# A change to a kernel

A Trainium2 kernel in Tile. Each change is traced through the code before it is run; then its result is given, and at the end why.

## The inputs

From the reference program:

~~~python
D_MODEL = 1024
BATCH = 1
SEQ = 512
DEPTH = 1
EPS = 1e-6
A_HEAD_DIM = 64
A_HEADS_PER_GROUP = 4
A_GROUPS = ((128, 1), (512, 4), (2048, 16))
A_HEADS = A_HEADS_PER_GROUP * len(A_GROUPS)
A_WIDTH = A_HEADS * A_HEAD_DIM
A_OUT = A_HEADS_PER_GROUP * A_HEAD_DIM
A_ROT_DIM = A_HEAD_DIM // 4
A_ROPE_THETA = 500000.0
B_HEADS = 8
B_NOPE = 64
B_ROPE = 32
B_QK = B_NOPE + B_ROPE
B_V = 64
B_Q_RANK = 512
B_KV_RANK = 256
B_ROPE_THETA = 10000.0
B_BLOCK = 128
B_OUT = B_HEADS * B_V
D_FF = 4 * D_MODEL
IN_A = 3 * A_WIDTH
IN_B = B_Q_RANK + B_KV_RANK + B_ROPE
IN_G = 2 * D_MODEL
IN_TOTAL = IN_A + IN_B + IN_G
CHUNK = 64
Q_BLOCK = 128
NEG_BIG = -1e30
EXP_CLIP = 60.0
D_MIX = D_MODEL
N_MIXERS = 4
GROUP_W = D_MIX // N_MIXERS
S5_CH = 16
S5_GROUPS = GROUP_W // S5_CH
S5_STATE = 64
S5_DT_MIN = 1e-3
S5_DT_MAX = 1e-1
HG_HEADS = 4
HG_DH = GROUP_W // HG_HEADS
FOX_HEADS = 4
FOX_DH = GROUP_W // FOX_HEADS
ML_HEADS = 4
ML_DH = GROUP_W // ML_HEADS
ML_CONV = 4
F32 = jnp.float32
def setup_inputs(seed=0):
    out = dict(first_inputs(seed))
    for name, value in second_inputs(seed + 1).items():
        if name != "x":
            out[name + "_2"] = value
    return out
def setup_inputs(seed=0):
    import zlib
    import numpy as np
    out = dict(_drawn_inputs(seed))
    spreads = {}
    factors = {'b_gate': 7.981,
     's5_lambda_re_2': 64.0,
     's5_c_re_2': 2.726,
     'mix_gain_2': 5.301,
     'ln_mix_pre_2': 3.481,
     'ln_mix_post_2': 4.694,
     'ln_ffn_pre_2': 4.369,
     'ln_ffn_post_2': 22.994,
     's5_b_re_2': 2.791,
     's5_b_im_2': 2.947,
     's5_c_im_2': 5.696}
    for name, (base, spread) in spreads.items():
        noise = np.random.default_rng([zlib.crc32(name.encode()), seed]).standard_normal(out[name].shape)
        drawn = base * np.exp(spread * noise) if base else spread * noise
        out[name] = jnp.asarray(drawn.astype(out[name].dtype))
    for name, factor in factors.items():
        out[name] = (out[name] * factor).astype(out[name].dtype)
    return out
~~~

## The kernel

This version passes the check below. Parts that the changes do not touch are left out, as marked.

~~~python
import math
from contextlib import ExitStack, contextmanager
import numpy as np
import concourse.bass as bass
import concourse.tile as tile
from concourse import mybir
from concourse._compat import with_exitstack
F32 = mybir.dt.float32
F32R = mybir.dt.float32r
BF16 = mybir.dt.bfloat16
U32 = mybir.dt.uint32
I32 = mybir.dt.int32
AF = mybir.ActivationFunctionType
OP = mybir.AluOpType
AX = mybir.AxisListType
D = 1024
T = 512
KD = D // 128
# ... lines 19 to 25 stand in the diff
    u = {}
    qkv = {"q": 0, "k": 768, "v": 1536}
    def rows(k0, n):
        return [128 * (k0 + i) for i in range(n)]
    for g in range(3):
        for nm in ("q", "k", "v"):
            c = list(range(qkv[nm] + 256 * g, qkv[nm] + 256 * g + 256))
            if nm == "v" and g == 0:
                c += list(range(3072, 3104))
            for h, (k0, n) in enumerate(TMK[len(c)]):
                u[f"A{nm}{g}", h] = ("w_in", rows(k0, n), c)
    for m in range(6):
        u["Bz", m] = ("w_in", rows(0, 8), list(range(2304 + 128 * m, 2432 + 128 * m)))
    heads = lambda hs, w, c0, n: [w * h + c0 + i for h in hs for i in range(n)]
    u["uqr"] = ("mla_w_uq", rows(0, 4), heads(range(8), 96, 64, 32))
    u["uv"] = ("mla_w_ukv", rows(0, 2), heads(range(8), 128, 64, 64))
    for p in range(4):
        u["uq", p] = ("mla_w_uq", rows(0, 4), heads((2 * p, 2 * p + 1), 96, 0, 64))
        u["uk", p] = ("mla_w_ukv", rows(0, 2), heads((2 * p, 2 * p + 1), 128, 0, 64))
    for m in range(16):
        u["G", m] = ("w_in", rows(0, 8), list(range(3104 + 128 * m, 3232 + 128 * m)))
    for q in range(2):
        u["oa", q] = ("w_o_a", rows(0, 2), list(range(512 * q, 512 * q + 512)))
    for q in range(4):
        u["ob", q] = ("w_o_b", rows(0, 4), list(range(256 * q, 256 * q + 256)))
    def output(nm, w, ks):
        for f in range(2):
            for i in range(0, len(ks), 2):
                u[nm, f, i // 2] = (w, [128 * k for k in ks[i:i + 2]], list(range(512 * f, 512 * f + 512)))
# ... lines 55 to 61 stand in the diff
                    u[(nm, g), k] = (w, rows(k0 + k, 1), list(range(D)))
    output("out", "w_out", range(8))
    for m in range(32):
        u["ff1", m] = ("w_ff1", rows(0, 8), list(range(128 * m, 128 * m + 128)))
    grouped("ff2", "w_ff2", FF1)
    for nm, c0 in (("s5u", 0), ("hq", 256), ("hf", 512), ("fq", 1280), ("fk", 1536), ("mq", 2052), ("mk", 2308)):
        for m in range(2):
            u[nm, m] = ("w_in_2", rows(0, 8), list(range(c0 + 128 * m, c0 + 128 * m + 128)))
    for nm, c0 in (("hi", 768), ("hg", 1024), ("fv", 1792), ("mv", 2564), ("mo", 2820)):
        c = list(range(c0, c0 + 256))
        if nm == "hi":
            c += list(range(2048, 2052)) + list(range(3076, 3084))
        for h, (k0, n) in enumerate(TMK[len(c)]):
            u[nm, h] = ("w_in_2", rows(k0, n), c)
    output("out2", "w_out_2", (0, 1, 2, 3, 6, 7, 4, 5))
    for m in range(22):
        u["gate", m] = ("w_ffn_gate_2", rows(0, 8), list(range(128 * m, 128 * m + 128)))
        u["up", m] = ("w_ffn_up_2", rows(0, 8), list(range(128 * m, 128 * m + 128)))
    grouped("down", "w_ffn_down_2", FF2)
    return u
UNITS = _units()
UOFF = {}
_o = 0
for _k, (_w, _r, _c) in UNITS.items():
    UOFF[_k] = _o
    _o += 128 * len(_r) * len(_c)
WTOTAL = _o
# ... lines 89 to 96 left out
GV = ("norm_mix_post", "norm_mlp_post", "ln_mix_post_2", "ln_ffn_post_2")
def _rope(tok, theta, rot):
    half = rot // 2
    f = np.float32
    inv = f(theta) ** (-(np.arange(half, dtype=f) * f(2.0) / f(rot)))
# ... lines 102 to 141 left out
def pack(inp):
    inp = {k: np.asarray(v) for k, v in inp.items()}
    inp = {k: (v[0] if k.endswith("_2") else v) for k, v in inp.items()}
    wp = np.empty(WTOTAL, np.float32)
    for k, (w, r, c) in UNITS.items():
        a = inp[w]
        o = UOFF[k]
        n = 128 * len(r) * len(c)
        c0 = c[0]
        cs = slice(c0, c0 + len(c)) if c == list(range(c0, c0 + len(c))) else c
        blk = np.stack([a[i:i + 128][:, cs] for i in r], 1)
        wp[o:o + n] = blk.reshape(-1)
    pv = np.zeros((128, NPV), np.float32)
    for k, (o, n) in PV.items():
        pv[:, o:o + n] = inp[k].reshape(n, 128).T
    xT = np.ascontiguousarray(inp["x"].reshape(T, KD, 128).transpose(2, 1, 0))
# ... lines 158 to 163 left out
    def gn(a):
        return a.reshape((8, 2) + a.shape[1:]).transpose((1, 2, 0) + tuple(range(3, a.ndim + 1))).reshape(
# ... lines 166 to 173 left out
    put("d", np.ascontiguousarray(inp["s5_d_2"].reshape(8, 32).T))
# ... lines 175 to 177 left out
    return {"xT": xT, "xt": np.ascontiguousarray(inp["x"].reshape(T, D)), "gv": gv, "wp": wp, "pv": pv, "cst": np.ascontiguousarray(cst), "p2": p2, "hm": _hmasks()}
@with_exitstack
def program(ctx: ExitStack, tc: tile.TileContext, A, out):
    nc = tc.nc
    PE, ACT, DVE, POOL = nc.tensor, nc.scalar, nc.vector, nc.gpsimd
    GLOBAL = {"xs": 16, "h": 8, "g": 18}
    WB = (3, 5)
    HEAD = 5
    cp = ctx.enter_context(tc.tile_pool(name="cst", bufs=1))
    wpool = ctx.enter_context(tc.tile_pool(name="w", bufs=1))
    gpool = ctx.enter_context(tc.tile_pool(name="glob", bufs=1))
    psum = ctx.enter_context(tc.tile_pool(name="ps", bufs=1, space=bass.MemoryType.PSUM))
    dram = ctx.enter_context(tc.tile_pool(name="scr", bufs=1, space=bass.MemoryType.DRAM))
    class CTX:
        pass
    @contextmanager
    def phase(name, **bufs):
        with ExitStack() as st:
            CTX.bufs = bufs
            for a, n in (("cp", "c"), ("sp", "s"), ("up", "u")):
                setattr(CTX, a, st.enter_context(tc.tile_pool(name=f"{n}_{name}", bufs=1, reuse_waits="tile")))
            yield
    def u(nm="u", dt=F32, tag="u"):
        if tag in GLOBAL:
            return gpool.tile([128, 512], dt, name=nm, tag=tag, bufs=GLOBAL[tag])
        return CTX.up.tile([128, 512], dt, name=nm, tag=tag, bufs=CTX.bufs[tag])
    def acc():
        return psum.tile([128, 512], F32, name="acc", tag="acc", bufs=4)
    def mps():
        return psum.tile([128, 512], F32, name="mps", tag="mps", bufs=2)
    def ops():
        return psum.tile([128, 512], F32, name="ops", tag="ops", bufs=2)
    def small(n, nm="s", bufs=8, p=128):
        return CTX.sp.tile([p, n], F32, name=nm, tag=f"s{nm}", bufs=bufs)
# ... lines 212 to 224 left out
    def wload(keys, pieces=1, between=None, eng=DVE):
        tiles = []
        for key in keys:
            _, r, c = UNITS[key]
            n = len(r) * len(c)
            new = lambda nm, dt, bufs: wpool.tile([128, 1024], dt, name=nm, tag=nm, bufs=bufs)[:, 0:n]
# ... lines 231 to 251 left out
    def wrows(nm, n, eng=DVE):
        return ktiles([wload([(nm, h)], eng=eng)[0] for h in range(len(TMK[n]))], 0, n)
    def mm3(ps, w, x, first, last):
        PE.matmul(ps, lhsT=w[0], rhs=x[0], start=first, stop=False)
        PE.matmul(ps, lhsT=w[0], rhs=x[1], start=False, stop=False)
        PE.matmul(ps, lhsT=w[1], rhs=x[0], start=False, stop=last)
    def split(src, scale=None, tag="u", nm="sp"):
        hi, lo = u(nm + "h", F32R, tag=tag), u(nm + "l", F32R, tag=tag)
        if scale is None:
            ACT.copy(hi, src)
            DVE.tensor_tensor(lo, src, hi.bitcast(F32), op=OP.subtract)
        else:
            ACT.activation(hi, src, AF.Copy, scale=scale)
            DVE.scalar_tensor_tensor(lo, src, scale, hi.bitcast(F32), op0=OP.mult, op1=OP.subtract)
        return hi, lo
# ... lines 267 to 269 left out
    HALF = (slice(0, 256), slice(256, 512))
    def lin(ps, w, xs, ts=ALL, ks=None):
# ... lines 272 to 274 left out
    def lin_fm(xs, keys, eng=DVE):
        ps = acc()
# ... lines 277 to 299 left out
    def layer(ms, keys, xs, sink, first=0, carry=None):
# ... lines 301 to 303 left out
        if head:
            before, pre = carry
            A, B = head[:(len(head) + 1) // 2], head[(len(head) + 1) // 2:]
            half = lambda i: (ops if i in spare else acc)()[:, 0:256]
            spare = (3, 4, 8, 9)
            with in_order(mybir.EngineType.PE):
                ps, ws = {}, {}
                def run(ms, h, hooks):
                    for m in ms:
                        if m not in ws:
                            ws[m] = wtile(keys(m))
                        ps[m, h] = half(len(ps))
                    woven([mm(ps[m, h], ws[m], k, HALF[h]) for k in range(n) for m in ms], hooks)
                def sinks(ms, h):
                    for m in ms:
                        sink(m, ps[m, h], HALF[h])
                def rows(h, *ms):
                    if pre.R:
                        pre.spread(h)
                        for a in ms:
                            sinks(a, h)
                hooks = {1 + 4 * b: [f] for b, f in enumerate(pre.turns(before, 1))}
                run(A, 0, {})
                if not pre.R:
                    sinks(A, 0)
                run(B, 0, {7: [lambda: rows(0, A)], **hooks})
                sinks(B, 0)
                run(B, 1, {8: [lambda: rows(1)]})
                if not pre.R:
                    sinks(B, 1)
                run(A, 1, {})
                sinks(head if pre.R else A, 1)
        for m in body:
            sink(m, lin_fm(xs, keys(m)), ALL)
    def by_token(ps, xs, ws, j, ks, n):
        t = slice(128 * j, 128 * j + 128)
        return [lambda k=k: mm3(ps, (xs[k][0][:, t], xs[k][1][:, t]), ws[k], k == 0, k == n - 1) for k in ks]
    def output(nm, xs, post, nxt, ahead=None, late=None):
        n = len(xs)
        post.gains()
        with in_order(mybir.EngineType.PE):
            for f in range(2):
                if f == 0 and ahead is not None:
# ... lines 347 to 352 left out
                for j in range(4):
                    ps = pss[j] if pss else acc()
                    turn = {3 + b: [t] for b, t in enumerate(nxt.turns(post, 0))} if f and j == 3 else {}
                    woven(by_token(ps, xs, ws, j, ks, n), turn)
                    post.sink(j, f, ps)
                    if f:
                        post.done(j, nxt)
    class Fill:
        def __init__(self, lag=1):
            self.plan, self.later = [], [None] * lag
        def __call__(self, n=1):
            for _ in range(n):
                f = None
                while self.plan:
# ... lines 367 to 370 left out
                    self.plan.pop(0)
                self.later.append(f)
                f = self.later.pop(0)
                if f is not None:
                    f()
    def lin_tm(ps, xs, pick, w, c0, n):
        K = len(xs)
        for k in range(K):
            wh, wl = w[k]
            xh, xl = pick(xs[k][0]), pick(xs[k][1])
            mm3(ps, (xh, xl), (wh[:, c0:c0 + n], wl[:, c0:c0 + n]), k == 0, k == K - 1)
    class SumSq:
        def __init__(self):
            self.t, self.seen, self.extra = None, set(), {}
        def add(self, src, ts=ALL, eng=None, keep=False):
            if self.t is None:
                self.t = gpool.tile([128, 512], F32, name="ss", tag="ss", bufs=2)
            n = (ts.start, ts.stop)
            if n == (0, T):
                if not self.seen:
                    self.seen = {(h.start, h.stop) for h in HALF}
                    ACT.activation(self.t, src, AF.Square)
                else:
                    for h in HALF:
                        self.add(src[:, h], h, eng)
            elif n not in self.seen:
                self.seen.add(n)
                ACT.activation(self.t[:, ts], src, AF.Square)
            else:
                s = gpool.tile([128, 256], F32, name="sq", tag="sq", bufs=2)
                ACT.activation(s, src, AF.Square)
                if keep:
                    self.extra.setdefault(ts.start, []).append(s)
                else:
                    (eng or DVE).tensor_tensor(self.t[:, ts], self.t[:, ts], s, op=OP.add)
        def sums(self, picks=None, ts=ALL):
            ps = mps()
            if picks is None:
                parts = []
                for h in HALF:
                    if ts.start <= h.start < ts.stop:
                        for t in (0, 128):
                            parts.append([self.t[:, h.start + t:h.start + t + 128]] +
                                         [e[:, t:t + 128] for e in self.extra.get(h.start, ())])
            else:
                parts = [[p(self.t)] for p in picks]
            for i, p in enumerate(parts):
                for n, a in enumerate(p):
                    PE.matmul(ps[0:a.shape[1], i:i + 1], lhsT=a, rhs=ones[:, 0:1], start=(n == 0),
                              stop=(n == len(p) - 1))
            return ps[:, 0:len(parts)]
# ... lines 422 to 424 left out
    def rsq(dst, src, n, pre=None):
        each(rsq_steps(dst, src, n, pre))
    def rsq_steps(dst, src, n, pre=None):
        m, c = dst.shape
        w = cp.tile([128, 64], F32, name="rsq", tag="rsq", bufs=3)
        x, y, t, d = (w[0:m, 16 * i:16 * i + c] for i in range(4))
        if pre is None:
            DVE.tensor_scalar(x, src, 1.0 / n, EPS, op0=OP.mult, op1=OP.add)
        else:
            for i in range(c):
                DVE.tensor_scalar(x[:, i:i + 1], src[:, i:i + 1], pre[1][:, i:i + 1], EPS, op0=OP.mult, op1=OP.add)
        yield
        DVE.tensor_scalar(d.bitcast(I32), x.bitcast(I32), -0.5, 1597463007.0, op0=OP.mult, op1=OP.add)
        DVE.tensor_scalar(y, x, -0.5, None, op0=OP.mult)
        yield
        for last in (False, False, True):
            if c > 4:
                DVE.tensor_tensor(t, d, d, op=OP.mult)
                yield
                DVE.tensor_tensor(t, t, y, op=OP.mult)
            else:
                for i in range(c):
                    e = slice(i, i + 1)
                    DVE.scalar_tensor_tensor(t[:, e], d[:, e], y[:, e], d[:, e], op0=OP.mult, op1=OP.mult)
            if last and pre is not None:
                DVE.tensor_tensor(d, d, pre[0], op=OP.mult)
            yield
            DVE.scalar_tensor_tensor(dst if last else d, t, 1.5, d, op0=OP.add, op1=OP.mult)
            yield
    def spread(r, n=4):
        ps = mps()
        for i in range(n):
            PE.matmul(ps[:, 128 * i:128 * i + 128], lhsT=r[:, i:i + 1].to_broadcast([128, 128]), rhs=ident,
                      start=True, stop=True)
        return ps
    class Post:
        def __init__(self, gk, old, new, tag):
            self.gk, self.old, self.new, self.tag = gk, old, new, tag
            self.ys = [[u("y", tag="h") for _ in range(2)] for _ in range(4)]
            small_ = lambda nm, n: cp.tile([128, n], F32, name=nm, tag=nm, bufs=2)
# ... lines 465 to 470 stand in the diff
            self.pre = pre, p2
        def gains(self):
            self.g = [u("gain", tag=self.tag) for _ in range(2)]
            for f in range(2):
                o = D * GV.index(self.gk) + 512 * f
                nc.sync.dma_start(out=self.g[f], in_=A["gv"][:, o:o + 512])
        def part(self, g, j, f, ps):
            y = self.ys[j][f]
            if g == 0:
# ... lines 480 to 485 stand in the diff
                DVE.tensor_tensor(y, ps, y, op=OP.add)
            src = y if part else ps
            square(src, self.ms[:, 2 * j + f:2 * j + f + 1])
            DVE.tensor_tensor(y, src, self.g[f], op=OP.mult)
        def load(self, j):
            self.hs[j] = gpool.tile([128, D], F32, name="hr", tag="hr", bufs=2)
            nc.sync.dma_start(out=self.hs[j], in_=self.old[128 * j:128 * j + 128])
        def done(self, j, nxt):
            self.load(j)
            if nxt is None:
                js = {1: (0, 1), 2: (2,), 3: (3,)}.get(j, ())
            else:
                js = {1: (0, 1), 3: (2, 3)}.get(j, ())
            if js:
                c = slice(js[0], js[-1] + 1)
                rsq(self.r[:, c], both(self.ms, c), 1, self.pre and tuple(p[:, c] for p in self.pre))
            for i in js:
                for f in range(2):
                    y = self.ys[i][f]
                    DVE.scalar_tensor_tensor(y, y, self.r[:, i:i + 1], self.hs[i][:, 512 * f:512 * f + 512],
                                             op0=OP.mult, op1=OP.add)
                    nc.sync.dma_start(out=self.new[128 * i:128 * i + 128, 512 * f:512 * f + 512], in_=y)
    def square(src, dst):
        junk = gpool.tile([128, 512], F32, name="junk", tag="junk", bufs=1)
        ACT.activation(junk, src, AF.Square, scale=D ** -0.5, accum_out=dst)
    def both(ms, c):
        t = cp.tile([128, 4], F32, name="msum", tag="msum", bufs=3)[:, 0:c.stop - c.start]
# ... lines 513 to 515 left out
    class Pre:
        def __init__(self, gk):
            self.gk = gk
            self.xs = [(u("xh", F32R, tag="xs"), u("xl", F32R, tag="xs")) for _ in range(KD)]
            self.ms = cp.tile([128, 8], F32, name="mspre", tag="mspre", bufs=2)
            self.r = cp.tile([128, 4], F32, name=f"r_{gk}")
            self.R = None
        def turns(self, post, h):
            def piece(b):
                tp = mps()
                for k in (2 * b, 2 * b + 1):
                    for j in (0, 1):
                        o = 256 * (k % 2) + 128 * j
                        PE.transpose(tp[:, o:o + 128], post.ys[2 * h + j][k // 4][:, 128 * (k % 4):128 * (k % 4) + 128],
                                     ident)
                for k in (2 * b, 2 * b + 1):
                    hi, lo = (x[:, HALF[h]] for x in self.xs[k])
                    src, g = tp[:, 256 * (k % 2):256 * (k % 2) + 256], pvc(self.gk, k)
                    ACT.activation(hi, src, AF.Copy, scale=g)
                    DVE.scalar_tensor_tensor(lo, src, g, hi.bitcast(F32), op0=OP.mult, op1=OP.subtract)
                if b == 3:
                    for j in (2 * h, 2 * h + 1):
                        for f in range(2):
                            square(post.ys[j][f], self.ms[:, 2 * j + f:2 * j + f + 1])
# ... lines 540 to 542 left out
        def spread(self, h):
            c = slice(2 * h, 2 * h + 2)
            rsq(self.r[:, c], both(self.ms, c), 1)
            ACT.copy(self.R[:, HALF[h]], spread(self.r[:, c], 2)[:, 0:256])
    def rope(X, tab, rot, eng):
        m, h = X.shape[0:2]
        half = rot // 2
        t = small(256, "rope", 2)[0:m]
        t1 = t[:, 0:h * rot].rearrange("p (h r) -> p h r", h=h)
        t2 = t[:, h * rot:2 * h * rot].rearrange("p (h r) -> p h r", h=h)
        b = lambda a: a[:, None, :].to_broadcast([m, h, a.shape[1]])
        eng.tensor_tensor(t1, X, b(tab[:, 0:rot]), op=OP.mult)
        eng.tensor_tensor(t2[:, :, 0:half], X[:, :, half:rot], b(tab[:, rot:rot + half]), op=OP.mult)
        eng.tensor_tensor(t2[:, :, half:rot], X[:, :, 0:half], b(tab[:, rot + half:2 * rot]), op=OP.mult)
        eng.tensor_tensor(X, t1, t2, op=OP.add)
    def tokpick(j):
        return lambda a: a[:, 128 * j:128 * j + 128]
    def mix1(new):
        H = [u("H", tag="h") for _ in range(KD)]
        ropes = CTX.cp.tile([128, nm_ - nr], F32, name="ropes")
        maskb = CTX.cp.tile([128, 768], BF16, name="maskb")
# ... lines 564 to 566 left out
        xs = []
        def inputs(p):
            for k in range(2 * p + 1, min(2 * p + 3, KD)) if p >= 0 else (0,):
                nc.sync.dma_start(out=H[k], in_=A["xT"][:, k, :])
                xs.append(split(H[k], pvc("norm_mix_pre", k), tag="xs", nm="x"))
# ... lines 572 to 574 left out
        nc.sync.dma_start(out=cst, in_=A["cst"][:, 0:nr])
        nc.sync.dma_start(out=ropes, in_=A["cst"][:, nr:nm_])
        POOL.tensor_copy(identb, ident)
        with tc.issue_after(last(mybir.EngineType.Pool)):
            nc.gpsimd.dma_start(out=maskb, in_=A["cst"][:, nm_:nm_ + 768])
        zp = [acc() for _ in range(NZ)]
        for k in range(KD):
            for m in range(NZ):
                mm3(zp[m], ws[m][k], xs[k], k == 0, k == KD - 1)
        zs, ssz = [], [SumSq(), SumSq()]
        def zsink(m, ps):
            sc = pvc("mla_q_norm", m) if m < 4 else pvc("mla_kv_norm", m - 4)
            zs.append(split(ps, sc, nm="z", tag="z"))
            ssz[m // 4].add(ps)
        msx = CTX.cp.tile([128, 8], F32, name="msx")
        with tc.issue_after(last(mybir.EngineType.Activation)):
            for j in range(4):
                xj = gpool.tile([128, D], F32, name="hr", tag="hr", bufs=2)
                nc.sync.dma_start(out=xj, in_=A["xt"][128 * j:128 * j + 128])
# ... lines 594 to 599 left out
        r_tm = CTX.cp.tile([128, 4], F32, name="r_tm")
        rsq(r_tm, both(msx, slice(0, 4)), 1)
        RX = u("RX")
        ACT.copy(RX, spread(r_tm))
# ... lines 604 to 608 left out
        rho = CTX.cp.tile([128, 8], F32, name="rho")
# ... lines 610 to 619 left out
        for m in range(8):
# ... lines 621 to 624 left out
            pa, pb = acc(), acc()
# ... lines 626 to 630 left out
            POOL.tensor_tensor(ta, ta, tb, op=OP.add)
            mix.append(split(ta, 0.5, tag="g", nm="mx"))
        po = Post("norm_mix_post", A["xt"], new, "u")
        pre = Pre("norm_mlp_pre")
        output("out", mix, po, pre)
        return po, pre
    def mixers1(xs, zs, r_tm, rho, RX, rp, maskb):
# ... lines 638 to 642 left out
        def gather_v(g):
            V = QKV[g]["v"] = []
            for b in range(5 if g == 0 else 4):
# ... lines 646 to 651 left out
                if g == 0:
                    lo, hi = max(128 * b - 64, 0), min(128 * b + 64, T)
# ... lines 654 to 767 left out
        class ItemA:
            def __init__(self, g, j0, e):
                self.g, self.j0, self.e = g, j0, e
                self.step = 2 if g else 1
                self.js = range(j0, j0 + self.step)
                self.nb = len(self.blocks(j0))
                self.W = sum(x[1] for x in self.blocks(j0))
            def blocks(self, j):
                if self.g:
                    return [(128 * j, 128, j)]
                lo, hi = max(128 * j - 64, 0), min(128 * j + 192, T)
# ... lines 779 to 782 left out
            def products(self):
                g, j0, W, step = self.g, self.j0, self.W, self.step
# ... lines 785 to 794 left out
                for jj, j in enumerate(self.js):
                    k0 = self.blocks(j)[0][0]
# ... lines 797 to 806 left out
            def softmax(self):
                g, j0, e, W, step, Sv = self.g, self.j0, self.e, self.W, self.step, self.Sv
# ... lines 809 to 836 left out
            def out(self):
                g, jp, e = self.g, self.j0 // 2, self.e
                if (g, jp) not in pos:
                    pos[g, jp] = ops()
                po = pos[g, jp].rearrange("p (j h d) -> p j h d", j=2, h=4)
                PTv = self.view(self.PT, self.nb)
                for jj, j in enumerate(self.js):
                    for a in range(2):
                        h = 2 * a + e
                        for b, (c0, w, v) in enumerate(self.blocks(j)):
                            PE.matmul(po[:, j % 2, h], lhsT=PTv[0:w, jj, a, b],
                                      rhs=QKV[g]["v"][v][0:w, 64 * h:64 * h + 64], start=(b == 0),
                                      stop=(b == self.nb - 1))
                if e and self.js[-1] % 2:
                    (ACT.copy if jp else DVE.tensor_copy)(OG[g, jp], pos[g, jp])
        def weights_a():
            half_unit = lambda nm: gpool.tile([128, 256], F32, name=nm, tag="sq", bufs=2)
            sn, cw = half_unit("sn")[:, 0:192], half_unit("cw")
            s5_ = sn.rearrange("p (o i g e) -> p o i g e", o=2, i=4, g=3)
            for o, pat in enumerate(("(i p) e -> p i e", "(p i) e -> p i e")):
                for g in range(3):
                    nc.sync.dma_start(out=s5_[:, o, :, g], in_=scr[g].rearrange(pat, i=4))
            sv = sn.rearrange("p (x g e) -> p x g e", x=8, g=3)
            M = cw[:, 0:32].rearrange("p (x h) -> p x h", x=8)
            w, w2 = (cw[:, c:c + 96].rearrange("p (x g h) -> p x g h", x=8, g=3) for c in (32, 128))
            DVE.tensor_tensor(M, sv[:, :, 0, 0:4], sv[:, :, 1, 0:4], op=OP.min)
            DVE.tensor_tensor(M, M, sv[:, :, 2, 0:4], op=OP.min)
            for g in range(3):
                DVE.tensor_tensor(w[:, :, g], M, sv[:, :, g, 0:4], op=OP.subtract)
            ACT.activation(w, w, AF.Exp)
            DVE.tensor_tensor(w2, w, sv[:, :, :, 4:8], op=OP.mult)
# ... lines 868 to 872 left out
            for (g, jp), o in OG.items():
                x = 4 * (g > 0) + 2 * jp
                ov = o.rearrange("p (j h d) -> p j h d", j=2, h=4)
                POOL.tensor_tensor(ov, ov, w[:, x:x + 2, g, :, None].to_broadcast([128, 2, 4, 64]), op=OP.mult)
        OA = []
        def combine_a():
            for a in range(2):
                ps = acc()
                for g in range(3):
                    for j in range(4):
                        dst = ps[:, 128 * j:128 * j + 128] if g == 0 else ps[:, j:T:4]
                        PE.matmul(dst, lhsT=OG[g, j // 2][:, 256 * (j % 2) + 128 * a:256 * (j % 2) + 128 * a + 128],
                                  rhs=ident, start=(g == 0 and j == 0), stop=(g == 2 and j == 3))
                OA.append(split(ps, nm="oa", tag="g"))
        OB, rls, last_pt = [], {}, [None]
        zero = CTX.cp.tile([128, 1], BF16, name="zero")
        POOL.memset(zero, 0.0)
        class ItemB:
            def __init__(self, p, i, e):
                self.p, self.i, self.e = p, i, e
            def scores(self):
# ... lines 894 to 896 left out
                S = acc()
# ... lines 898 to 907 left out
            def turn(self):
# ... lines 909 to 911 left out
                (ACT.copy if self.e else DVE.tensor_copy)(self.PT, tp)
            def out(self):
# ... lines 914 to 917 left out
                if i == 0:
                    pos["b", p] = ops()
                    PE.matmul(pos["b", p], lhsT=identb, rhs=zero.to_broadcast([128, 512]), start=True, stop=False)
                po = pos["b", p]
                for kt in range(4):
                    for f, PT in enumerate((last_pt[0], self.PT)):
                        h = 2 * p + f
                        PE.matmul(po[64 * f:64 * f + 64, 128 * i:128 * i + 128],
                                  lhsT=VB[kt][:, 64 * h:64 * h + 64], rhs=PT[:, 128 * kt:128 * kt + 128],
                                  start=False, stop=(i == 3 and kt == 3))
                if i == 3:
                    OB.append(split(po, nm="ob", tag="h"))
        hb = CTX.cp.tile([128, 16], F32, name="hb")
        DVE.tensor_scalar(hb, pvc("b_gate", 0, 16), 0.5, None, op0=OP.mult)
        gates = {}
        def gate(m, tag):
            w, ps = wtile([("G", m)]), acc()
            lin(ps, w, xs, ks=range(0, 4))
            yield
# ... lines 937 to 940 left out
            yield
        def mixed(gens, picks):
            for g in picks:
                yield next(gens[g])
            for g in gens:
                yield from g
# ... lines 947 to 959 left out
        for n in range(len(items) + 4):
            if n < len(items):
# ... lines 962 to 969 left out
                elif n % 2 == 0:
                    items[n].scores(items[n + 1])
                fill(fills[n] if n < 16 else 1 if n % 8 in (1, 3) or n >= 40 and n % 2 else 0)
            if n == 24:
                combine_a()
            lag = 1 if n < 16 else 2
            while turned < len(items) and turned <= n - lag:
                items[turned].turn()
                turned += 1
            while outed < turned and outed <= n - lag - 1:
                items[outed].out()
                outed += 1
                if outed == 16:
                    weights_a()
        fill(2)
        fill.plan.extend(gate(m, "g") for m in order[14:16])
# ... lines 986 to 992 stand in the diff
            ms = list(range(n0, n0 + n))
            todo = [x for m in ms[lead:] for x in tiles(m)]
            layer(todo, lambda key: [key], xs, sink, first=0 if g else HEAD, carry=carry)
            lead = 1 if g + 1 < len(sizes) else 0
            layer([x for m in range(n0 + n, n0 + n + lead) for x in tiles(m)], lambda key: [key], xs, sink)
            if g < len(between):
                with ExitStack() as st:
# ... lines 1000 to 1005 stand in the diff
                    ws = ktiles([wload([((nm, g), f, i)])[0] for i in range(n // 2)], 0, 512)
                    for j in range(4):
                        ps = acc()
                        woven(by_token(ps, hs, ws, j, range(n), n), {})
                        post.part(g, j, f, ps)
            else:
                post.gains()
                wk = [wload([((nm, g), k)])[0] for k in range(n)]
                ws = [ktiles(wk, 512 * f, 512) for f in range(2)]
                with in_order(mybir.EngineType.PE):
                    for j in range(4):
                        pss = acc(), acc()
                        steps = [by_token(pss[f], hs, ws[f], j, range(n), n) for f in range(2)]
                        if nxt is None and j == 3:
                            woven(steps[0], {})
                            post.sink(j, 0, pss[0], True)
                            woven(steps[1], {})
                            post.sink(j, 1, pss[1], True)
                        else:
                            turn = {3 + b: [t] for b, t in enumerate(nxt.turns(post, 0))} if j == 3 else {}
                            woven([st for pair in zip(*steps) for st in pair], turn)
                            for f in range(2):
                                post.sink(j, f, pss[f], True)
                        post.done(j, nxt)
            n0 += n
    def ffn1(carry, old, new, s5):
        r2 = cp.tile([128, 4], F32, name="r2f")
        pre = carry[1]
        hid = {}
        def sink(key, ps, ts):
            m = key[1]
            if m not in hid:
                hid[m] = u("hidh", F32R, tag="hid"), u("hidl", F32R, tag="hid")
            hi, lo = (t[:, ts] for t in hid[m])
            a = u("relu")[:, ts]
            ACT.activation(a, ps, AF.Relu)
            ACT.activation(hi, a, AF.Square)
            POOL.tensor_tensor(a, a, a, op=OP.mult)
            DVE.tensor_tensor(lo, a, hi.bitcast(F32), op=OP.subtract)
        def stats():
            DVE.tensor_scalar(r2, both(pre.ms, slice(0, 4)), EPS, None, op0=OP.add)
            DVE.reciprocal(r2, r2)
            po.scaled(r2)
# ... lines 1049 to 1051 left out
        po = Post("norm_mlp_post", old, new, "hid")
        nxt = Pre("ln_mix_pre_2")
        groups(FF1, lambda m: [("ff1", m)], pre.xs, sink, carry, "ff2", hid, po, nxt,
               [lambda: (stats(), step(maps[0])()), step(*maps), step(maps[1]), s5.tables])
        return po, nxt
    def cmul(re, im, ar, ai, br, bi, t, eng=POOL):
        eng.tensor_tensor(t[0], ar, br, op=OP.mult)
        eng.tensor_tensor(t[1], ai, bi, op=OP.mult)
        eng.tensor_tensor(re, t[0], t[1], op=OP.subtract)
# ... lines 1061 to 1063 left out
    class S5:
        def scalars(self):
            n5 = P2OFF["gb"][0]
            self.p2 = p2 = CTX.cp.tile([128, n5], F32, name="p2")
            nc.scalar.dma_start(out=p2, in_=A["p2"][:, 0:n5])
# ... lines 1069 to 1071 left out
            sc = CTX.cp.tile([128, 32, 8], F32, name="s5s")
# ... lines 1073 to 1086 left out
            for q, dst in ((0.25, uph[0]), (0.0, uph[1])):
                DVE.tensor_scalar(w0, ang, 1.0 / (2 * math.pi), q, op0=OP.mult, op1=OP.add)
                DVE.tensor_scalar(w0, w0, MAGIC, None, op0=OP.add)
                DVE.tensor_scalar(w0, w0, MAGIC, None, op0=OP.subtract)
# ... lines 1091 to 1118 left out
            DVE.tensor_tensor(w0, w0, w1, op=OP.subtract)
            DVE.tensor_tensor(cf[1], w0, den, op=OP.mult)
            self.b3 = lambda a, hb=None: (a if hb is None else a[:, 4 * hb:4 * hb + 4])[:, :, None].to_broadcast(
                [128, 8 if hb is None else 4, 16])
# ... lines 1123 to 1133 left out
        def maps(self, hb):
            pw, tq, b3 = self.pw, self.tq, self.b3
            h4 = slice(4 * hb, 4 * hb + 4)
# ... lines 1137 to 1139 left out
            for t in VP + CP + [C0]:
                POOL.memset(t, 0.0)
            def pad(dst, i, src, neg=False):
                d = dst.rearrange("p (b i e q) -> p b i e q", b=4, i=4, e=2)
                for e in range(2):
                    r = slice(64 * e, 64 * e + 64)
                    POOL.tensor_scalar(d[r, :, i, e, :], src[r], -1.0 if neg else 1.0, 0.0, op0=OP.mult, op1=OP.add)
# ... lines 1147 to 1196 left out
        def tables(self):
# ... lines 1198 to 1207 left out
            ts = [u("s5u", tag="s5") for _ in range(2)]
# ... lines 1209 to 1218 left out
    def mix2(carry, old, new, s5):
# ... lines 1220 to 1235 left out
        pre = carry[1]
        pre.rows()
        xs, rt, RX = pre.xs, pre.r, pre.R
        first = {}
# ... lines 1240 to 1248 left out
        layer([(nm, m) for nm in ("s5u", "hf", "hq") for m in range(2)], lambda key: [key], xs, first_sink,
              first=HEAD, carry=carry)
        rh = CTX.cp.tile([128, 4], F32, name="rh2")
        DVE.tensor_scalar(rh, rt, 0.5, None, op0=OP.mult)
        with in_order(mybir.EngineType.PE):
            Y, NC, ahead = mixers2(xs, rt, rh, RX, first, s5, p2, pc, wglu, causal, hm, again)
        po, nxt = Post("ln_mix_post_2", old, new, "u"), Pre("ln_ffn_pre_2")
        output("out2", Y, po, nxt, ahead, lambda: NC.end(1))
        return po, nxt
    def mixers2(xs, rt, rh, RX, first, s5, p2, pc, wglu, causal, hm, again):
        def fm(nm, m, sink, eng=DVE):
# ... lines 1260 to 1265 left out
        def tm(nm, sink, n=256, eng=DVE):
# ... lines 1267 to 1278 left out
        def two(nm, tag="u"):
            ts = [u(nm, tag=tag), u(nm, tag=tag)]
# ... lines 1281 to 1352 left out
        def s5_end(r):
# ... lines 1354 to 1357 left out
            for m in range(2):
                DVE.tensor_tensor(ya[m], ya[m], RA, op=OP.mult)
                hi, lo = u("yah", F32R, tag="g"), u("yal", F32R, tag="g")
# ... lines 1361 to 1419 left out
        _, HV = two("hv", "g")
# ... lines 1421 to 1474 left out
        def conv(half, lst):
            def sink(m, ps):
# ... lines 1477 to 1500 left out
        def fox_sink(nm):
            r1, r2, sg, sc = {"fq": (64, 96, 1.0, 0.125), "fk": (96, 64, -1.0, 1.0)}[nm]
            def sink(m, ps):
# ... lines 1504 to 1523 left out
        def s256_scores():
            ts = {}
# ... lines 1526 to 1543 left out
        def s128_scores():
            ts = []
# ... lines 1546 to 1615 left out
        class Headnorm:
            def __init__(self, O, mul, extra, gi, nm):
                self.O, self.mul, self.extra, self.gi = O, mul, extra, gi
                self.res = [(u(nm + "h", F32R), u(nm + "l", F32R)) for _ in range(2)]
            def part(self, i):
                O = self.O[i]
# ... lines 1622 to 1626 left out
                if self.extra is not None:
                    sv = ssq.rearrange("p (j h) -> p j h", j=2)
# ... lines 1629 to 1634 left out
            def end(self, i):
# ... lines 1636 to 1640 left out
                for a in range(2):
                    g = pvc("mix_gain_2", self.gi + a)
                    hi, lo = (x[:, HALF[i]] for x in self.res[a])
# ... lines 1644 to 1652 left out
        def d_scores(h, ncm, blocks, ST):
            m, e = h // 2, h % 2
            rr = slice(64 * e, 64 * e + 64)
            for i in blocks:
                t0, n = 128 * i, T - 128 * i
# ... lines 1658 to 1724 left out
        with tc.issue_after(sets.ins):
# ... lines 1726 to 1729 left out
            parts = [coarse(m) for m in range(2)]
            next(parts[0])
            each(parts[0])
            next(parts[1])
            gates_log()
            with tc.issue_after(last(mybir.EngineType.DVE)):
                X1 = s5_in(1)
                each(parts[1])
# ... lines 1738 to 1755 left out
        po = [ops(), ops()]
        reg = lambda j, h: po[j // 2][:, 256 * (j % 2) + 64 * h:256 * (j % 2) + 64 * h + 64]
# ... lines 1758 to 1770 left out
        for li, L in enumerate((1, 2, 4, 8, 16, 32)):
# ... lines 1772 to 1778 left out
        HO, _ = two("ho", "h")
        for i in range(2):
            for j in (2 * i, 2 * i + 1):
                for h in range(4):
                    m, e = h // 2, h % 2
                    cd = slice(256 * m + 64 * j, 256 * m + 64 * j + 64)
# ... lines 1785 to 1787 left out
            (ACT.copy if i else DVE.tensor_copy)(HO[i], po[i])
# ... lines 1789 to 1791 left out
        MO, _ = two("mo")
        ST, dpo = {}, {}
        half = CTX.cp.tile([128, 4], F32, name="half")
        POOL.memset(half, 0.5)
        ncm = d_rows(0)
        fill(1)
        for n in range(5):
# ... lines 1799 to 1807 left out
            if n:
                if n % 2:
                    dpo = [ops(), ops()]
# ... lines 1811 to 1817 left out
        ND = Headnorm(MO, lambda o, i: DVE.scalar_tensor_tensor(o, SOt[i], 1.0, o, op0=OP.add, op1=OP.mult),
                      half, 6, "yd")
# ... lines 1820 to 1823 left out
        def out_ahead():
            ws, pss = ahead
            ws += ktiles([wload([("out2", 0, i)])[0] for i in range(4)], 0, 512)
            for j in range(4):
                pss.append(acc())
                for ks in ((0, 1, 2), (3, 4, 5)):
                    woven(by_token(pss[j], Y, ws, j, ks, 8), {})
                    yield
        items = [(i, h) for i in (0, 1, 3, 2) for h in range(4)]
        P, PT, cpo, cfl = {}, {}, {}, {}
        for n in range(len(items) + 4):
            if n < len(items):
                c_scores(*items[n], P, cfl)
            elif n == len(items):
# ... lines 1838 to 1856 left out
        while plan:
            fill(1)
        return Y, NC, ahead
    def ffn2(carry, old, new):
        pre = carry[1]
        pre.rows()
        R = pre.R
        hid, sil = {}, {}
        def sink(key, ps, ts):
            nm, m = key
            if nm == "gate":
                if m not in sil:
                    sil[m] = u("sil")
                a = sil[m][:, ts]
# ... lines 1871 to 1886 stand in the diff
    s5 = S5()
    with phase("f1", u=3, hid=14, s5=6):
# ... lines 1889 to 1895 stand in the diff
    from concourse.bass_utils import run_bass_kernel_spmd
    arrays = pack(inputs)
    nc = bacc.Bacc("TRN2", target_bir_lowering=False, num_devices=1)
    aps = {n: nc.dram_tensor(f"in_{n}_dram", a.shape, mybir.dt.from_np(a.dtype), kind="ExternalInput").ap()
           for n, a in arrays.items()}
    o = nc.dram_tensor("out_0_dram", (T, D), F32, kind="ExternalOutput").ap()
    with tile.TileContext(nc, schedule_with_timeline_sim=True) as tc:
        program(tc, aps, o)
    r = run_bass_kernel_spmd(nc, [{f"in_{n}_dram": a for n, a in arrays.items()}], core_ids=[0])
    got = r.results[0]["out_0_dram"]
    return np.ascontiguousarray(got.reshape(1, T, D))
~~~

## The check

Each version is built for the chip and then run in the instruction-level simulator with its race detector on. The run must end, and the outputs must be finite and agree with the reference within bounds. A version can fail by a data race, a semaphore race, a deadlock, NaN or inf, wrong values, a read of memory that it has not written, or a refusal by the build. The simulator fills memory that was never written with NaN and refuses most reads of bytes that still belong to an earlier tile. Tile gives a tile its slot at its first write; tiles of one tag take their slots in the order in which the code first writes them, while other ready work may be reordered; a deadlock over slots is found when the kernel is built. The race detector takes semaphore waits and drains, with what follows from them, as order. Queue order serves between TensorE's matmuls and transposes, except in the row-tile case below; on another engine it does not order a compute instruction's write after an earlier compute instruction's read, whatever the distance. It also counts as data races, when nothing orders them, two engines on one PSUM bank and 32-partition quadrant, reads included; two matmuls from different row tiles of one tiling mode into one bank and quadrant; and two Pool instructions in which different Q7 cores both read or both write the same 16 partitions, the cores being counted from each operand's start partition. A wait on an engine's compute instruction covers its earlier compute instructions. Most reads of SBUF or PSUM bytes last written under another tensor's name are refused, padding included.

## Change 1, to the kernel above

~~~diff
--- before.py
+++ after.py
@@ -19,7 +19,8 @@
 EPS = 1e-6
 NEG = -1e30
 FF1 = (6, 6, 6, 6, 4, 4)
-FF2 = (8, 6, 4, 4)
+FF2 = (4, 4, 4, 4, 6)
+SEVEN = ("down",)
 TMK = {256: ((0, 4), (4, 4)), 268: ((0, 3), (3, 3), (6, 2)), 288: ((0, 3), (3, 3), (6, 2)),
        384: ((0, 2), (2, 2)), 512: ((0, 2),)}
 def _units():
@@ -55,7 +56,12 @@
     def grouped(nm, w, sizes):
         for g, n in enumerate(sizes):
             k0 = sum(sizes[:g])
-            if g + 1 < len(sizes):
+            if g + 1 < len(sizes) and nm in SEVEN:
+                for r in range(2):
+                    for f in range(2):
+                        u[(nm, g), r, f] = (w, [128 * (k0 + r + 2 * i) for i in range(2)],
+                                            list(range(512 * f, 512 * f + 512)))
+            elif g + 1 < len(sizes):
                 output((nm, g), w, range(k0, k0 + n))
             else:
                 for k in range(n):
@@ -465,6 +471,7 @@
             self.ms, self.r = small_("mspost", 8), small_("rpost", 4)
             self.pre = None
             self.hs = {}
+            self.s1, self.s3, self.p7 = {}, {}, {}
         def scaled(self, pre):
             p2 = cp.tile([128, 4], F32, name="rpost2", tag="rpost2", bufs=2)
             DVE.tensor_tensor(p2, pre, pre, op=OP.mult)
@@ -480,6 +487,34 @@
                 ACT.copy(y, ps)
             else:
                 DVE.tensor_tensor(y, ps, y, op=OP.add)
+        def seven(self, g, i, j, ps):
+            (y11, y12), (y21, y22) = self.ys[j], self.ys[j + 2]
+            more = lambda y, s: POOL.tensor_tensor(y, y, s, op=OP.add)
+            plus = lambda d, s: DVE.tensor_tensor(d, ps, s, op=OP.add)
+            if i == 1:
+                s = self.s1[j] = u("sv", tag="g")
+                ACT.copy(s, ps)
+                if g:
+                    more(y11, s)
+            elif i == 2:
+                plus(y11, y11 if g else self.s1[j])
+            elif i == 7:
+                self.p7[j] = ps
+            elif i == 6:
+                v, w = self.s1[j] if g else y12, u("sw", tag="g")
+                plus(v, self.s1[j])
+                DVE.tensor_tensor(w, self.p7[j], v, op=OP.add)
+                self.s3[j] = w
+                if g:
+                    more(y12, v)
+                    more(y21, w)
+                    more(y22, w)
+            elif i == 4:
+                plus(y21, y21 if g else self.s3[j])
+            elif i == 5:
+                plus(y22, y22 if g else self.s3[j])
+            else:
+                plus(y12, y12)
         def sink(self, j, f, ps, part=False):
             y = self.ys[j][f]
             if part:
@@ -986,7 +1021,67 @@
         while fill.plan:
             fill()
         return gates, OA, OB
-    def groups(sizes, tiles, xs, sink, carry, nm, hid, post, nxt, between=()):
+    class Pairs:
+        def __init__(self):
+            self.a, self.n, self.first, self.ops = {}, {}, {}, {}
+        def add(self, m, a, ts):
+            self.a[m] = a
+            p = m // 2
+            self.n[p] = self.n.get(p, 0) + ts.stop - ts.start
+            if self.n[p] == 2 * T:
+                self.pair(p, self.a.pop(2 * p), self.a.pop(2 * p + 1))
+        def pair(self, p, a, b):
+            t0, t1 = HALF
+            x, y = u("sx"), u("sy")
+            POOL.tensor_tensor(x[:, t0], a[:, t1], b[:, t1], op=OP.add)
+            POOL.tensor_tensor(x[:, t1], x[:, t0], a[:, t0], op=OP.subtract)
+            POOL.tensor_tensor(y[:, t0], a[:, t0], a[:, t1], op=OP.subtract)
+            POOL.tensor_tensor(y[:, t1], b[:, t0], x[:, t1], op=OP.subtract)
+            if p % 2 == 0:
+                self.first[p // 2] = u("a0h", F32R, tag="g"), u("a0l", F32R, tag="g")
+            a0 = tuple(t[:, HALF[p % 2]] for t in self.first[p // 2])
+            ACT.copy(a0[0], a[:, t0])
+            DVE.tensor_tensor(a0[1], a[:, t0], a0[0].bitcast(F32), op=OP.subtract)
+            bs, xs, ys = (split(t, tag="g", nm="pr") for t in (b, x, y))
+            half = lambda s, t: tuple(v[:, t] for v in s)
+            self.ops[p] = {1: a0, 2: half(bs, t0), 4: half(bs, t1), 5: half(xs, t0), 6: half(xs, t1),
+                           7: half(ys, t0), 3: half(ys, t1)}
+    def seven(nm, g, pairs, post):
+        W = {}
+        for r, f in ((0, 0), (1, 0), (1, 1), (0, 1)):
+            W[r, f] = CTX.up.tile([128, 1024], F32, name="wq", tag="wq", bufs=4)
+            o = UOFF[(nm, g), r, f]
+            nc.sync.dma_start(out=W[r, f], in_=A["wp"][o:o + 128 * 1024].rearrange("(p n) -> p n", p=128))
+        A0, B0, B1, t = W[0, 0], W[1, 0], W[1, 1], W[0, 1]
+        def parts(raw):
+            hi, lo = (wpool.tile([128, 1024], F32R, name=n, tag=n, bufs=WB[1]) for n in ("whi", "wlo"))
+            ACT.copy(hi, raw)
+            DVE.tensor_tensor(lo, raw, hi.bitcast(F32), op=OP.subtract)
+            return [(hi[:, 512 * i:512 * i + 512], lo[:, 512 * i:512 * i + 512]) for i in range(2)]
+        def weights():
+            yield 1, parts(A0)
+            yield 2, parts(B0)
+            POOL.tensor_tensor(t, B1, t, op=OP.subtract)
+            yield 7, parts(t)
+            POOL.tensor_tensor(t, t, A0, op=OP.add)
+            yield 6, parts(t)
+            POOL.tensor_tensor(B0, B0, t, op=OP.subtract)
+            POOL.tensor_tensor(t, B1, t, op=OP.subtract)
+            yield 4, parts(B0)
+            yield 5, parts(t)
+            yield 3, parts(B1)
+        bank = {}
+        for i, w in weights():
+            for j in range(2):
+                if i in (7, 5):
+                    bank[j] = ops()
+                ps = bank[j] if i in (7, 5, 3) else acc()
+                for k in range(2):
+                    xh, xl = pairs.ops[2 * g + k][i]
+                    c = slice(128 * j, 128 * j + 128)
+                    mm3(ps, (xh[:, c], xl[:, c]), w[k], k == 0 and i != 3, k == 1)
+                post.seven(g, i, j, ps)
+    def groups(sizes, tiles, xs, sink, carry, nm, hid, post, nxt, between=(), pairs=None):
         n0 = 0
         lead = 0
         for g, n in enumerate(sizes):
@@ -1000,6 +1095,10 @@
                     for e in (mybir.EngineType.Pool, mybir.EngineType.DVE, mybir.EngineType.Activation):
                         st.enter_context(tc.issue_after(last(e)))
                     between[g]()
+            if g + 1 < len(sizes) and pairs is not None:
+                seven(nm, g, pairs, post)
+                n0 += n
+                continue
             hs = [hid[m] for m in ms]
             if g + 1 < len(sizes):
                 for f in range(2):
@@ -1871,16 +1970,19 @@
                 DVE.tensor_tensor(a, ps, R[:, ts], op=OP.mult)
                 ACT.activation(a, a, AF.Silu)
                 return
+            a = sil[m][:, ts]
+            DVE.tensor_tensor(a, a, ps, op=OP.mult)
+            if m < sum(FF2[:-1]):
+                pairs.add(m, sil[m], ts)
+                return
             if m not in hid:
                 hid[m] = u("hidh", F32R, tag="g"), u("hidl", F32R, tag="g")
             hi, lo = (t[:, ts] for t in hid[m])
-            a = sil[m][:, ts]
-            DVE.tensor_tensor(a, a, ps, op=OP.mult)
             ACT.copy(hi, a)
             DVE.tensor_tensor(lo, a, hi.bitcast(F32), op=OP.subtract)
-        po = Post("ln_ffn_post_2", old, new, "u")
+        po, pairs = Post("ln_ffn_post_2", old, new, "u"), Pairs()
         groups(FF2, lambda m: [("gate", m), ("up", m)], pre.xs, sink, carry, "down", hid, po, None,
-               [lambda: po.scaled(pre.r)])
+               [lambda: po.scaled(pre.r)], pairs)
     hd = [dram.tile([T, D], F32, name=f"hd{i}") for i in range(3)]
     with phase("m1", u=10, z=12):
         carry = mix1(hd[0])
@@ -1889,7 +1991,7 @@
         carry = ffn1(carry, hd[0], hd[1], s5)
     with phase("m2", u=20):
         carry = mix2(carry, hd[1], hd[2], s5)
-    with phase("f2", u=6):
+    with phase("f2", u=8):
         ffn2(carry, hd[2], out)
 def kernel(**inputs):
     import concourse.bacc as bacc
~~~

### Trace

1. Hunks in order.
- `FF2` becomes (4, 4, 4, 4, 6), and `SEVEN` is new.
- `grouped` packs non-last "down" groups as four [128, 1024] quarter units (r, f).
- `Post` gains `s1`, `s3`, `p7` and `seven`, which uses tag g for sv and sw and updates the `ys` tiles.
- `Pairs` makes sx and sy (tag u) and split operands (tag g).
- `seven(nm, g, pairs, post)` uses new tag wq (4 x 4 KiB), whi/wlo with `bufs=WB[1]`, and banks from acc and ops.
- `groups` routes non-last groups there.
- The `ffn2` sink feeds `pairs.add` for m < 16 and hid pairs for m = 16..21.
- Phase f2 has u=8.

2. Packing. Group g has k0 = 4g. Unit (r, f) holds rows 128*(4g+r) and 128*(4g+r+2), columns 512f to 512f+511. With two row blocks, n = 128*2*512 = 128*1024 elements, which equals the DMA's `o:o + 128 * 1024`. `parts` slices 512*i, so i=0 goes with hidden tile 4g+r (pair 2g) and i=1 with 4g+2+r (pair 2g+1). This matches `pairs.ops[2 * g + k]`. The sizes sum to 22, and sum(FF2[:-1]) = 16. Correct.

3. Algebra. Is this a valid seven-product scheme? A11=a[t0], A12=b[t0], A21=a[t1], A22=b[t1].
- x[t0] = A21+A22 = S1, x[t1] = S1-A11 = S2, y[t0] = A11-A21 = S3, y[t1] = A12-S2 = S4.
- Weights: t = B22-B12 for 7, then t = B22-B12+B11 = T2 for 6, B0 = B21-T2 for 4, t = B22-T2 = B12-B11 for 5, and B22 for 3.
- C11 = P1+P2. v = P1+P6 and w = v+P7. C21 = w+P4, since B0 carries the negated sign. C22 = w+P5. C12 = v+P5+P3.

In `Post.seven`, i=2 gives y11, i=6 puts v in y12 and w in s3, i=4 gives y21, i=5 gives y22, and i=3 adds P5+P3 to y12. For g > 0, `more` adds s1, v and w to the running sums. The values are right.

4. Product 3 on bank 5. `k == 0 and i != 3` keeps start off, so it adds to P5. The DVE read of P5 into y22 precedes it in code, and Tile orders the same-bank pair. The Trainium skill's PSUM page says bits stay set until the next `first_mm` on that bank and quadrant, and that a synchronised mid-group read is allowed. Each j has its own ops bank, and nothing else starts in it before product 3. Closed.

5. The ops tag has 2 slots. Product 7 takes both. They are read at i=6 by `DVE.tensor_tensor(w, self.p7[j], v, ...)`, and product 5 takes the next two after that. The product-6 matmuls use acc, so there is no cycle. w has one PSUM input, which is legal, and no Pool instruction has a PSUM operand.

6. Tag g has 18 slots. Two pairs hold 2 (a0) + 2*6 = 14. sv adds 2 and sw adds 2, which makes 18. At g=3, does the lead tile m=16 overflow it? Its hid pair makes 16, and sv0 and sv1 make 18. sw0 and sw1 come at i=6. The a0 pair is last read by product 1, which is already issued on PE, so those two slots free without depending on sw. Closed. The last group holds 12, which also fits.

7. Tag u has 8 slots. A head of five keys is gate0, up0, gate1, up1, gate2, so 3 sil tiles are live, plus sx and sy, and perhaps R, which is made in an unprinted line. That is at most 6. Gains add 2 only at the last group. No excess shows. In space, f2 now holds 8*2 + 4*4 = 32 KiB of `up` tiles, below phase m2's 20*2 = 40 KiB. The `cp` tiles of each phase are not all printed, but growth looks covered.

8. wq: four tiles, all loaded at the start of each `seven`. Group g+1's loads wait for group g's last readers, and the B1 split is the last. Those readers need whi/wlo slots, which free as PE finishes each product. Each product holds one whi and one wlo tile, so 5 slots suffice.

9. Last group. The else branch is unchanged: `wk = [wload([((nm, g), k)])[0] for k in range(n)]`. Its unit is `rows(k0 + k, 1), list(range(D))`, so len(r)*len(c) = 1024, one whole [128, 1024] tile for hi and one for lo per k. n was 4 for the old FF2, and FF1's last group is also 4. It is now 6. How many split tiles can be live? `WB = (3, 5)`, and the new `parts` names whi and wlo from the same `wpool` with `bufs=WB[1]` = 5. The body of `wload` that passes the counts is left out, but its printed `new` uses tag=nm and an explicit bufs, and HEAD = 5 held weight tiles fits five slots. `output` holds 4.

10. Trip by hand, with five slots.
- k=0..4 take slots 0..4. The sixth tile (k=5) is first written after them and needs one of them released.
- Every j uses every k: `by_token(pss[f], hs, ws[f], j, range(n), n)` with j = 0..3. Tile k=0 is last read at j=3, f=1. The same holds for k=1..4, so none frees before j=3.
- j=0 issues k=0..4, and then its k=5 matmul needs the sixth tile.
- Under `in_order(mybir.EngineType.PE)`, j=3's matmuls follow j=0's k=5 matmul.

So the split copy for k=5 waits for j=3, j=3 waits for j=0's k=5, and that waits for the split copy.

11. Could reordering escape it? j=0 and j=1 hold the four acc banks (`pss = acc(), acc()`). j=2 needs j=0's banks evacuated by `post.sink`, which needs j=0's k=5 product. The cycle therefore stands even without the PE order. `pieces` could divide a load, but it would not reduce the 6 x 1024 columns that must be resident. The older 8-tile and 6-tile groups went through the other branch with n//2 = 4 or 3 units of 1024 columns, so they never needed more than four.

12. Weighing. The arithmetic, packing, PSUM reuse and tag g all close. The only fault found is the last group of 6 against 5 weight slots. It does not depend on the schedule, and the slot allocator would meet it while the kernel is built. The remaining doubt is the unprinted count inside `wload`. The forecast is a slot deadlock at build.

Verdict before the run: it deadlocks (chance of passing: 8 in 100).

### Result

The version deadlocked.

~~~text
DeadlockException: Deadlock detected!
Tile hr_13568 (needed by I-13569, InstDMACopy from kernel.py::527) is waiting for a slot of tag 'hr' (without tag= or offset=, a tile's tag is its name) of pool 'glob' (bufs=2); all of that tag's slots are held by hr_13447, hr_13495.
Tile whi_13396 (needed by I-13399, InstTensorCopy from kernel.py::248) is waiting for a slot of tag 'whi' (without tag= or offset=, a tile's tag is its name) of pool 'w' (bufs=5); all of that tag's slots are held by whi_13366, whi_13372, whi_13378, whi_13384, whi_13390.
If the tiles on a line above must be live at the same time, raise bufs= for their tag or give some of them another tag.
  line 2004, in kernel: with tile.TileContext(nc, schedule_with_timeline_sim=True) as tc:
~~~

## Trying a fix

Steps 9 and 10 found it: `whi_13396` is the copy for k=5 of the last group, and `whi_13366` to `whi_13390` are k=0..4 in the five slots. `hr_13568` is the third residual, behind it. `FF2` needs groups of four and a last one of at most five.

~~~diff
--- before.py
+++ after.py
@@ -20,5 +20,5 @@
 NEG = -1e30
 FF1 = (6, 6, 6, 6, 4, 4)
-FF2 = (4, 4, 4, 4, 6)
+FF2 = (4, 4, 4, 4, 4, 2)
 SEVEN = ("down",)
 TMK = {256: ((0, 4), (4, 4)), 268: ((0, 3), (3, 3), (6, 2)), 288: ((0, 3), (3, 3), (6, 2)),
~~~

The sizes still sum to 22. Five groups take the seven products, and the last holds two weight tiles in five slots; packing and `sum(FF2[:-1])` = 20 follow `FF2`. No pool grows. Tag g at g=4 is the old g=3 case: 14 operands, two for the lead tile m=20, then sv and sw, with the a0 slots released. The main risks are a race or a numerical error that the build failure hid, and somewhat more rounding from a fifth group. Chance of passing: 83 in 100.

The patched version stopped with an error in the simulator.

~~~text
RuntimeError: I-11589: start=False matmul into ops_11569 outside an open accumulation group in that PSUM bank (none started, already stopped, or the data belongs to another group): missing start=True?
~~~

### A second try, on top of the first

The first fault is gone: the build ended and the simulator ran. It now shows one that the slot deadlock hid. Counting back from `I-11589` gives tiles and instructions in code order: two for the split copy and subtract, two for the whi and wlo tiles, and eight for each product-5 part (one ops tile, six matmuls, one DVE add). That lands on `ops_11569`, so `I-11589` is product 3's first matmul for j=0. Product 5 passed `k == 1` as `last`, which stopped its group, while `k == 0 and i != 3` gives product 3 no start. The flag line in `seven` is the fault. Leaving product 5 open would make `plus(y22, ...)` read an open group. A separate group for product 3 avoids that, and y12 must then also add product 5.

~~~diff
--- before.py
+++ after.py
@@ -514,4 +514,5 @@
             elif i == 5:
                 plus(y22, y22 if g else self.s3[j])
+                plus(y12, y12)
             else:
                 plus(y12, y12)
@@ -1074,5 +1075,5 @@
         for i, w in weights():
             for j in range(2):
-                if i in (7, 5):
+                if i in (7, 5, 3):
                     bank[j] = ops()
                 ps = bank[j] if i in (7, 5, 3) else acc()
@@ -1080,5 +1081,5 @@
                     xh, xl = pairs.ops[2 * g + k][i]
                     c = slice(128 * j, 128 * j + 128)
-                    mm3(ps, (xh[:, c], xl[:, c]), w[k], k == 0 and i != 3, k == 1)
+                    mm3(ps, (xh[:, c], xl[:, c]), w[k], k == 0, k == 1)
                 post.seven(g, i, j, ps)
     def groups(sizes, tiles, xs, sink, carry, nm, hid, post, nxt, between=(), pairs=None):
~~~

Each product now opens and closes its own group, and y12 becomes v + P5 + P3 through two DVE adds with one PSUM input each. Product 3 takes the two ops slots once both product-5 reads in each are done, and those reads do not depend on product 3, so no cycle arises. No pool grows. What remains is a race or a value error later in the run, which neither message could show; the algebra recounts correctly. Chance of passing: 84 in 100.

The patched version passed the check.

The pass confirms both cures for the check: the last group of 2 fits its weight slots, and product 3 opens its own group. The patched version was not run on a chip. The separate start gives up the PSUM addition of products 5 and 3, for one more DVE add per `j` in each group; the first patch gives up the last group of 6. Leaving product 5 open instead was not tried.

## Why change 1 failed

The rule of the first fault comes from the code: a last group rereads all its weight tiles for every `j`, so it may have at most as many hidden tiles as tags `whi` and `wlo` have slots. The kernel before the change was protected by a last group of 4.

The second fault has another rule. In the simulator, a matmul with `start=False` issued as `mm3` issues it needs an accumulation group that is still open in its PSUM bank, and product 5's `k == 1` had closed it. The Trainium skill's PSUM page says that the `last_mm` flag has no observable effect on trn2 and that the bits stay set until the next `first_mm` matmul there. By that rule product 3 would still have added onto product 5 on a chip; the refusal is the simulator's. Giving product 3 its own start and adding product 5 to `y12` on DVE satisfies both.

On a chip. The build stops while the instructions are being ordered, so no program exists and nothing reaches a chip.

The trace in hindsight. Steps 9 to 11 decided the first run and hold, and the acc banks close the cycle even without the PE order. Recounted, these hold too: 2 + 2*6 = 14 and 18 slots for tag g, 16 + 16 = 32 KiB in f2, and the seven-product algebra.

Step 9 took the slot count from `WB`, since the body of `wload` is left out; the message confirms 5. Step 7's space argument also rested on unprinted tiles. The trace did not mention the blocked `hr` load.

Step 4 called product 3 closed on the strength of the chip's written-bits. It did not weigh the `stop` that product 5 sets at `k == 1`, and the run after the first try was refused there. Step 12 counted this PSUM reuse among the parts that close, but for the check it was a second fault, hidden by the deadlock.

To carry over. When group sizes are changed, take the branch each group goes through and count the weight tiles that must be live at once against `bufs`. A last group that is reread for every token block needs all its tiles resident, while one split by column half needs half as many. When a matmul adds onto an earlier product's bank, check the earlier product's `stop` as well as its own `start`.
